# A change to a kernel

A Trainium2 kernel in Tile. Each change is traced through the code before it is run; then its result is given, and at the end why.

## The inputs

From the reference program:

~~~python
D_MODEL = 2048
BATCH = 1
SEQ = 256
DEPTH = 2
GRID_W = 64
CTX_LEN = 256
N_BRANCH = 4
BRANCH_W = 512
HEAD_DIM = 64
NA_HEADS = BRANCH_W // HEAD_DIM
NA_WIN_ROWS = 8
NA_WIN_COLS = 16
POOL_SIZES = (2, 4, 8, 16)
POOL_GROUP = BRANCH_W // len(POOL_SIZES)
GQA_Q_HEADS = BRANCH_W // HEAD_DIM
GQA_KV_HEADS = 2
Q_BLOCK = 128
ROPE_THETA = 10000.0
CONV_WIDTH = 31
EPS = 1e-6
PROJ_PARTS = (
    ("a_k", BRANCH_W), ("a_v", BRANCH_W),
    ("c_k", GQA_KV_HEADS * HEAD_DIM), ("c_v", GQA_KV_HEADS * HEAD_DIM),
    ("a_q", BRANCH_W), ("c_q", BRANCH_W),
    ("a_gate", BRANCH_W), ("b_in", BRANCH_W), ("b_gate", BRANCH_W),
    ("c_gate", BRANCH_W), ("d_glu", 2 * BRANCH_W), ("d_gate", BRANCH_W),
    ("merge", N_BRANCH * D_MODEL),
)
KV_COLS = 2 * BRANCH_W + 2 * GQA_KV_HEADS * HEAD_DIM
IN_COLS = sum(w for _, w in PROJ_PARTS)
kernel_name = "hybrid_parallel_gated_diffusion_block"
_drawn_inputs = setup_inputs
def setup_inputs(seed: int = 0) -> dict:
    key = jax.random.key(seed)
    ks = jax.random.split(key, 24)
    f = jnp.float32
    nrm = lambda k, shape, s: jax.random.normal(k, shape, f) * s
    return {
        "x": nrm(ks[0], (BATCH, SEQ, D_MODEL), 1.0),
        "c": nrm(ks[1], (BATCH, D_MODEL), 1.0),
        "ctx": nrm(ks[2], (BATCH, CTX_LEN, D_MODEL), 1.0),
        "c_ctx": nrm(ks[3], (D_MODEL,), 1.0),
        "w_ada": nrm(ks[4], (DEPTH, D_MODEL, 3 * D_MODEL), D_MODEL ** -0.5),
        "b_ada": nrm(ks[5], (DEPTH, 3 * D_MODEL), 0.01),
        "g_pre": 1.0 + nrm(ks[6], (DEPTH, D_MODEL), 0.05),
        "g_post": 1.0 + nrm(ks[7], (DEPTH, D_MODEL), 0.05),
        "w_in": nrm(ks[8], (DEPTH, D_MODEL, IN_COLS), D_MODEL ** -0.5),
        "na_rpb": nrm(ks[9], (DEPTH, NA_HEADS, 2 * NA_WIN_ROWS - 1, 2 * NA_WIN_COLS - 1), 0.1),
        "pool_w": nrm(ks[10], (DEPTH, len(POOL_SIZES), POOL_GROUP, POOL_GROUP), POOL_GROUP ** -0.5),
        "pool_scale": 1.0 + nrm(ks[11], (DEPTH, BRANCH_W), 0.1),
        "q_norm": 1.0 + nrm(ks[12], (DEPTH, HEAD_DIM), 0.05),
        "k_norm": 1.0 + nrm(ks[13], (DEPTH, HEAD_DIM), 0.05),
        "conv_w": nrm(ks[14], (DEPTH, CONV_WIDTH, BRANCH_W), CONV_WIDTH ** -0.5),
        "conv_b": nrm(ks[15], (DEPTH, BRANCH_W), 0.01),
        "conv_ln_g": 1.0 + nrm(ks[16], (DEPTH, BRANCH_W), 0.05),
        "conv_ln_b": nrm(ks[17], (DEPTH, BRANCH_W), 0.01),
        "conv_pw": nrm(ks[18], (DEPTH, BRANCH_W, BRANCH_W), BRANCH_W ** -0.5),
        "w_branch": nrm(ks[19], (DEPTH, N_BRANCH, BRANCH_W, D_MODEL), BRANCH_W ** -0.5),
        "w_out": nrm(ks[20], (DEPTH, D_MODEL, D_MODEL), D_MODEL ** -0.5),
    }
def setup_inputs(seed=0):
    import zlib
    import numpy as np
    out = dict(_drawn_inputs(seed))
    spreads = {}
    factors = {'b_ada': 3.121,
     'na_rpb': 8.0,
     'q_norm': 8.0,
     'k_norm': 8.0,
     'conv_b': 8.0,
     'conv_ln_g': 2.957,
     'conv_ln_b': 8.0}
    for name, (base, spread) in spreads.items():
        noise = np.random.default_rng([zlib.crc32(name.encode()), seed]).standard_normal(out[name].shape)
        drawn = base * np.exp(spread * noise) if base else spread * noise
        out[name] = __import__('jax').numpy.asarray(drawn.astype(out[name].dtype))
    for name, factor in factors.items():
        out[name] = (out[name] * factor).astype(out[name].dtype)
    return out
~~~

## The kernel

This version passes the check below. Parts that the changes do not touch are left out, as marked.

~~~python
from contextlib import ExitStack
from collections import deque
import numpy as np
import concourse.bass as bass
import concourse.tile as tile
from concourse import mybir
from concourse._compat import with_exitstack
F32 = mybir.dt.float32
F32R = mybir.dt.float32r
AF = mybir.ActivationFunctionType
ALU = mybir.AluOpType
AX = mybir.AxisListType
D = 2048
NK = 16
# ... lines 15 to 41 left out
CST = {}
# ... lines 43 to 48 left out
class Step:
    __slots__ = ("unit", "half", "mm", "post", "pre", "pulls", "again", "cap")
    def __init__(self, unit, half, mm, post=None, pre=None, pulls=("", ""), again=False, cap=1.9):
        self.unit, self.half, self.mm, self.post, self.pre = unit, half, mm, post, pre
        self.pulls, self.again, self.cap = pulls, again, cap
class Unit:
    def __init__(self, src, widths, raw="raw", split="w", keep=False):
        self.src, self.widths, self.keep = src, widths, keep
        self.rpool, self.spool = raw, split
        self.raw = None
        self.hi = {}
        self.lo = {}
class Kernel:
# ... lines 62 to 68 stand in the diff
        self.tc, self.nc, self.a, self.out = tc, tc.nc, a, out
        nc = tc.nc
        self.V, self.S, self.T, self.G = nc.vector, nc.scalar, nc.tensor, nc.gpsimd
        pool = lambda n, b, **k: ctx.enter_context(tc.tile_pool(name=n, bufs=b, **k))
        self.cp = pool("const", 1)
        self.rp = pool("raw", self.NRAW)
        self.hp = pool("whi", self.NHI)
        self.lp = pool("wlo", self.NLO)
# ... lines 77 to 81 left out
        self.units = []
# ... lines 83 to 89 left out
    def u(self, p="u", dt=F32):
        return self.up.tile([128, 512], dt, name=self.nm(p), tag="u")
    def us(self, n, T, p="u", dt=F32):
        if T == 512:
            return [self.u(p, dt)[:, :] for _ in range(n)]
        r = []
        while len(r) < n:
# ... lines 97 to 101 left out
    def sm(self, n):
        return self.sp.tile([128, 64], F32, name=self.nm("sm"), tag="sm")[:, 0:n]
    def const(self, name, w, dt=F32):
        return self.cp.tile([128, w], dt, name=name)
    def defer(self, fn):
        self.dq.append(fn)
    def flush(self):
        q, self.dq = self.dq, []
        for fn in q:
            fn()
# ... lines 112 to 118 left out
    def split(self, hi, lo, src, lag=False):
        self.S.copy(hi, src)
        sub = lambda: self.V.tensor_tensor(lo, src, hi.bitcast(F32), ALU.subtract)
        self.defer(sub) if lag else sub()
    def mm3(self, out, wh, wl, xh, xl, first, last):
        mm = self.T.matmul
        mm(out, wh, xh, start=first, stop=False)
        mm(out, wh, xl, start=False, stop=False)
        mm(out, wl, xh, start=False, stop=last)
    def cst(self, l, name, i=0, n=1):
        o, _ = CST[name]
        return self.cs[:, l * NCST + o + i:l * NCST + o + i + n]
    def rstd(self, src, n, inv):
        V = self.V
        v, s, r, t = (self.sm(n) for _ in range(4))
        V.tensor_scalar(v, src, inv, EPS, ALU.mult, ALU.add)
# ... lines 135 to 141 left out
    def tok_sums(self, acc, T, out):
        accs = acc if isinstance(acc, list) else [acc]
        for j in range(T // 128):
            for i, a in enumerate(accs):
                self.T.matmul(out[:, 2 * j:2 * j + 2], a[:, j * 128:(j + 1) * 128], self.ones[:, 0:2],
                              start=i == 0, stop=i == len(accs) - 1)
    def tok_bcast(self, r, T, out, step=2):
        for j in range(T // 128):
            self.T.matmul(out[:, j * 128:(j + 1) * 128], r[:, step * j:step * j + 1].to_broadcast([128, 128]),
                          self.ident, is_transpose=True)
    def add(self, unit, half, mm, **k):
        if unit not in self.units[-2:]:
            self.units.append(unit)
        self.prog.append(Step(unit, half, mm, **k))
    def later(self, d, fn):
        self.later_q.append([self.j + d, fn])
    def pull(self, q):
        i = 0
        while i < len(q):
# ... lines 161 to 166 left out
            if not light:
                break
        return i > 0
    def need(self, fn, what):
        n = 0
        if not fn():
            self.flush()
        while not fn():
            assert self.pull(self.side) or self.pull(self.back), what
            self.flush()
            n += 1
        if n:
            self.log.append((self.j, what, n))
# ... lines 180 to 197 stand in the diff
            if i >= len(prog) or i > self.j + (self.LOOK if self.j > self.SLOW else 1) or prog[i].unit.raw is None:
                return False
            if prog[i].again or prog[i].unit.spool == "u":
                return True
            return len({(id(p.unit), p.half) for p in prog[self.j:i + 1] if p.unit.spool == "w"}) <= n
        def piece(i, pool, n, dt_op):
            x, h = prog[i].unit, prog[i].half
            w, o = x.widths[h], sum(x.widths[:h])
            if x.spool == "w":
                t = [pool.tile([128, 1024], F32R, name=self.nm(n), tag=n)[:, 0:w]]
            else:
                t = [self.u(n, F32R)[:, 0:512] for _ in range(w // 512)]
            w //= len(t)
            for k, d in enumerate(t):
                dt_op(d, x.raw[:, o + k * w:o + (k + 1) * w], k)
            return t
        def hi_op(i):
# ... lines 215 to 233 stand in the diff
                while nh <= nl or (nh == nl + 1 and ahead(nh, self.NHI)):
                    hi_op(nh)
                    nh += 1
                lo_op(nl)
                nl += 1
            for fn in post:
                fn()
            post = []
            due = [f for f in self.later_q if f[0] <= self.j]
            self.later_q = [f for f in self.later_q if f[0] > self.j]
            for _, fn in due:
                fn()
            if st.pre:
                st.pre()
            hi, lo = st.unit.hi[st.half], st.unit.lo[st.half]
            if st.again or not st.unit.keep:
                del st.unit.hi[st.half], st.unit.lo[st.half]
            if st.unit.spool == "w":
                hi, lo = hi[0], lo[0]
            self.cap = st.cap
            for part in range(2):
                if part:
                    self.flush()
# ... lines 257 to 262 stand in the diff
        for fn in post:
            fn()
        self.flush()
        return self.log
    def setup(self):
        nc, a, V, S = self.nc, self.a, self.V, self.S
        self.cs = self.const("cs", 2 * NCST)
        self.ct = self.const("ct", 32)
        self.ident = self.const("ident", 128)
        self.onesr = self.const("onesr", 128, F32R)
        self.ones = self.const("ones", 128)
        self.perm = self.const("perm", 128)
        self.hsum = self.const("hsum", 50, F32R)
        self.row1 = self.const("row1", 32, F32R)
        self.sx = self.const("sx", 8)
        self.zs = self.const("zs", 8)
# ... lines 279 to 285 stand in the diff
        for k in range(NK):
            t = self.u("x")
            nc.sync.dma_start(t, a["xT"][k])
            self.x.append(t)
        for i, n in enumerate(("ident", "cst", "perm")):
            nc.sync.dma_start(self.cs if n == "cst" else getattr(self, n), a[n])
# ... lines 292 to 305 stand in the diff
            S.activation(t, self.x[k], AF.Square)
            if k:
                V.tensor_tensor(sq, sq, t, ALU.add)
            else:
                sq = t
        st = {}
        def sums():
            p = st["p"] = self.ps()
            self.tok_sums(sq, 512, p)
        def rstd():
            V.tensor_copy(self.sx, st["p"][:, 0:8])
            st["r"] = self.rstd(self.sx, 8, 1.0 / D)
        def bcast():
            p = st["p"] = self.ps()
            self.tok_bcast(st["r"], 512, p)
        def copy():
# ... lines 322 to 335 stand in the diff
            V.tensor_scalar(self.hlf[:, l * 132 + 124:l * 132 + 132], self.cst(l, "ln_g", 0, 8), 0.5, None, ALU.mult)
    def mod_cols(self, l, k, scale, shift):
        ab = self.ab[l].rearrange("p (k c s) -> p k c s", c=2, s=2)
        self.V.tensor_scalar(ab[:, k, 0, :], scale, self.cst(l, "b_scale", k), self.cst(l, "g_pre", k),
                             ALU.add, ALU.mult)
        self.V.tensor_scalar(ab[:, k, 1, :], shift, self.cst(l, "b_shift", k), None, ALU.add)
    def modulate(self, l, k, s, out, xn):
        ab = self.ab[l].rearrange("p (k c s) -> p k c s", c=2, s=2)
        self.S.activation(out, xn, AF.Identity, scale=ab[:, k, 0, s:s + 1], bias=ab[:, k, 1, s:s + 1])
    def startup(self):
        V, S, T = self.V, self.S, self.T
        self.hh, self.hl = [None] * NK, [None] * NK
        def build(k):
            xn = self.x[k]
            for s in range(2):
                self.modulate(0, k, s, xn[:, s * 256:(s + 1) * 256], xn[:, s * 256:(s + 1) * 256])
            hi, lo = self.u("hh", F32R), self.u("hl", F32R)
            self.split(hi, lo, xn, lag=True)
# ... lines 354 to 386 stand in the diff
                    self.later(2 + i, lambda i=i: build(2 * g + i))
            return post
        pk = {}
        def kout(k, h):
            def mm(hi, lo, part):
                for c in (((0, 1), (2, 3)), ((4, 5), (6,)))[h][part]:
                    if k == 0:
                        pk[c] = self.ps("pk")
                    s = slice((c - 4 * h) * 128, (c - 4 * h + 1) * 128)
                    self.mm3(pk[c], hi[:, s], lo[:, s], self.hh[k][0], self.hl[k][0], k == 0, k == 15)
            return mm
        def kpost():
            for c, (n, i) in enumerate(KO[0]):
# ... lines 400 to 409 stand in the diff
                    x = Unit(self.a[f"wk0{h}"][k], [512 - 128 * h], raw="u")
                    self.add(x, 0, kout(k, h), post=kpost if k == 15 and h else None)
                    yield
        ks = add_k()
# ... lines 414 to 420 stand in the diff
    def store(self, l, n, i, p):
        V, S = self.V, self.S
        L = self.L
        T = L["T"] if n not in ("a_k", "a_v", "c_k", "c_v") else 512
        p = p[:, 0:T]
        if n.endswith("_gate"):
            b = n[0]
            t = self.slot(b + "g", i, T)
# ... lines 429 to 443 left out
        else:
            t = self.slot(n, i, T)
            S.copy(t, p)
            L[n, i] = t
    def slot(self, key, i, T, dt=F32):
# ... lines 449 to 455 left out
    def try_gate(self, b, i):
        L = self.L
        if (b, i) in L["gate"] and (b, i) in L["outr"] and (b, i) not in L["done"]:
            t = L["gate"].pop((b, i))
# ... lines 460 to 465 left out
    def proj_mm(self, box, xh, xl, T, half, nk=8):
        def mm(hi, lo, part):
            if half == 0 and part == 0:
                box.append(self.ps("pm"))
            XH, XL = xh(), xl()
            for i in range(part * nk // 2, (part + 1) * nk // 2):
                k = half * nk + i
                s = slice(i * 128, (i + 1) * 128)
                o = 0
                n = len(XH[k])
                for e, (ph, pl) in enumerate(zip(XH[k], XL[k])):
                    w = ph.shape[-1]
                    wh, wl = (hi[:, s], lo[:, s]) if not isinstance(hi, list) else (
                        t[i // 4][:, i % 4 * 128:i % 4 * 128 + 128] for t in (hi, lo))
                    self.mm3(box[0][:, o:o + w], wh, wl, ph, pl, k == 0 and e == 0,
                             k == 2 * nk - 1 and e == n - 1)
                    o += w
        return mm
    def pool_task(self, l):
        L, V, S, T = self.L, self.V, self.S, self.T
# ... lines 486 to 489 left out
        inv = [self.u("inv") for _ in range(2)]
# ... lines 491 to 494 left out
        self.split(ph, pl, pw, lag=True)
# ... lines 496 to 500 left out
        def finish(g, acc):
            d = {}
            def parts():
                d["h"], d["l"] = self.us(1, W, "dh", F32R)[0], self.us(1, W, "dl", F32R)[0]
                self.split(d["h"], d["l"], acc, lag=True)
            def mm():
                d["p"] = self.ps()[:, 0:W]
                s = slice(g * 128, (g + 1) * 128)
                self.mm3(d["p"], ph[:, s], pl[:, s], d["h"], d["l"], True, True)
            def evac():
                o = self.slot("ob", g, W)
                S.activation(o, d.pop("p"), AF.Copy, scale=self.cst(l, "pool_scale", g))
                self.defer(lambda: self.out_ready("b", g, o))
            return deque([lambda: None, parts, lambda: None, lambda: None, mm, evac])
        self.spent = 0
        for g, ksz in enumerate(POOLS):
            src = L.pop(("b_in", g))
            acc = self.us(1, W, "pacc")[0]
            a3 = acc.rearrange("p (s t) -> p s t", s=ns)
            u3 = src.rearrange("p (s t) -> p s t", s=ns)
            V.tensor_copy(acc, src)
            for d in range(-(ksz // 2), ksz - ksz // 2):
                if d == 0:
                    continue
                lo, hi = max(0, -d), min(256, 256 - d)
                V.tensor_tensor(a3[:, :, lo:hi], a3[:, :, lo:hi], u3[:, :, lo + d:hi + d], ALU.add)
# ... lines 527 to 535 left out
            V.tensor_tensor(acc, acc, src, ALU.subtract)
# ... lines 537 to 539 left out
        while any(fins):
            tick()
            yield
    def conv_task(self, l):
        L, V, S, T = self.L, self.V, self.S, self.T
# ... lines 545 to 550 left out
        while self.busy:
            self.pull(self.back)
            yield
        for i in range(4):
            src = L.pop(("du", i))
            acc = self.slot("cacc", i, W)
            a3 = acc.rearrange("p (s t) -> p s t", s=ns)
            u3 = src.rearrange("p (s t) -> p s t", s=ns)
            c = i * TAPS + TAPS // 2
            V.tensor_scalar(acc, src, hlf[:, c:c + 1], self.cst(l, "conv_b", i), ALU.mult, ALU.add)
            for j in range(TAPS):
# ... lines 562 to 564 left out
                lo, hi = max(0, -d), min(256, 256 - d)
                c = i * TAPS + j
                V.scalar_tensor_tensor(a3[:, :, lo:hi], u3[:, :, lo + d:hi + d], hlf[:, c:c + 1], a3[:, :, lo:hi],
# ... lines 568 to 578 left out
        self.split(th, tl, t, lag=True)
# ... lines 580 to 582 left out
        T.matmul(p, self.onesr, th, start=True, stop=False)
        T.matmul(p, self.onesr, tl, start=False, stop=True)
# ... lines 585 to 599 left out
        r = self.rstd(p[:, 0:W // 64], W // 64, 1.0 / 512)
# ... lines 601 to 607 left out
        for i in range(7):
# ... lines 609 to 615 left out
            if 0 <= i - 3 < 4:
                self.split(sh[i - 3], sl[i - 3], accs[i - 3], lag=True)
# ... lines 618 to 625 left out
    def conv_pw(self, l):
        x = Unit(self.a["convpw"][l], [1024, 1024])
        def mm(half):
            def f(hi, lo, part):
                L = self.L
                W = L["T"]
                c = 2 * half + part
                if c == 0:
                    self.need(lambda: "conv" in L, "conv")
                sh, sl = L["conv"]
                p = L["cp", c] = self.ps()[:, 0:W]
                for k in range(4):
                    s = slice((part * 4 + k) * 128, (part * 4 + k + 1) * 128)
                    self.mm3(p, hi[:, s], lo[:, s], sh[k], sl[k], k == 0, k == 3)
            return f
        def post(half):
            def f():
                L = self.L
                for c in (2 * half, 2 * half + 1):
                    o = self.slot("od", c, L["T"])
                    self.S.activation(o, L.pop(("cp", c)), AF.Copy, scale=0.5)
# ... lines 647 to 650 left out
        for half in range(2):
            self.add(x, half, mm(half), post=post(half))
    def attn(self, units):
        n = len(units)
        at = lambda i: units[i] if 0 <= i < n else None
        units[0]["prep"][0]()
        yield
        units[0]["prep"][1]()
# ... lines 659 to 687 left out
    def att_s(self, x):
        q, kd, kl = (x["pair"][n][x["row"] // 64] for n in ("q", "kd", "kl"))
        if x["lat"]:
            ss = [self.ps("s")[:, :] for _ in range(2)]
# ... lines 692 to 700 left out
    def stack(self, src, w):
        r = self.us(2, w, "qs", F32R)
        for h, t in enumerate(r):
            a, b = slice(64 * h, 64 * h + 64), slice(64 - 64 * h, 128 - 64 * h)
            self.S.copy(t[a], src[a])
            self.defer(lambda t=t, a=a, b=b: self.V.tensor_tensor(t[b], src[a], t[a].bitcast(F32), ALU.subtract))
        return r
    def double(self, src):
        kd, kl = [self.u("kd", F32R) for _ in range(2)], [self.u("kl", F32R) for _ in range(2)]
        for h in range(2):
            a, b = slice(64 * h, 64 * h + 64), slice(64 - 64 * h, 128 - 64 * h)
            for o in (a, b):
                self.S.copy(kd[h][o], src[a])
            def low(t=kd[h], a=a, b=b, d=kl[h]):
                for o in (a, b):
                    self.V.tensor_tensor(d[o], src[a], t[a].bitcast(F32), ALU.subtract)
            self.defer(low)
        return kd, kl
    def vstack(self, p3, h):
        t = self.u("vs", F32R)
        t3 = t.rearrange("p (t f) -> p t f", t=4)
        self.split(t3[:, :, 0:64], t3[:, :, 64:128], p3[:, :, h * 64:(h + 1) * 64], lag=True)
        return [t[:, k * 128:(k + 1) * 128] for k in range(4)]
    def att_soft(self, x):
        V, S = self.V, self.S
        ss = x.pop("ss")
        st = x["st"] = self.sm(8)
        b = x["pair"].get("bias") if x["lat"] else None
        P = x["P"] = self.us(2, 512 if x["lat"] else 256, "P")
        for t in range(2):
            if b:
                V.scalar_tensor_tensor(ss[t][:, 0:256], b[x["row"] // 64][:, t * 256:(t + 1) * 256], 8.0,
                                       ss[t][:, 0:256], ALU.mult, ALU.add)
            V.tensor_reduce(st[:, t:t + 1], ss[t], axis=AX.X, op=ALU.max)
            V.tensor_scalar(st[:, 2 + t:3 + t], st[:, t:t + 1], -0.125, None, ALU.mult)
            S.activation(P[t], ss[t], AF.Exp, scale=0.125, bias=st[:, 2 + t:3 + t], accum_out=st[:, 4 + t:5 + t])
    def att_norm(self, x):
        st, P = x.pop("st"), x["P"]
        self.V.reciprocal(st[:, 6:8], st[:, 4:6])
        for t in range(2):
            self.S.activation(P[t], P[t], AF.Copy, scale=st[:, 6 + t:7 + t])
    def att_tr(self, x, c):
        o = 256 * c if x["lat"] else 0
        p = x["pt", c] = self.ps("pt")
        for k in range(2):
            for t in range(2):
                self.T.matmul(p[:, k * 256 + t * 128:k * 256 + t * 128 + 128],
                              x["P"][t][:, o + k * 128:o + (k + 1) * 128], self.ident, is_transpose=True)
        if c:
            del x["P"]
    def att_ev(self, x, c):
        x["th", c], x["tl", c] = self.u("th", F32R), self.u("tl", F32R)
        self.split(x["th", c], x["tl", c], x.pop(("pt", c)), lag=True)
    def att_pv(self, x):
        p = x["o"] = self.ps("o")[:, 0:256]
        vs = x["pair"]["vs"][x["row"] // 64]
# ... lines 757 to 763 left out
    def att_out(self, x):
        b, i = x["out"]
        p = x.pop("o")
# ... lines 767 to 771 left out
        r = slice(x["row"], x["row"] + 64)
        o = 0 if x["lat"] else 256
        t = self.us(1, 256, "oo")[0]
        self.S.copy(t[0:64, :], p[64:128, :])
        def add():
            self.V.tensor_tensor(L[key][r, o:o + 256], p[0:64, :], t[0:64, :], ALU.add)
            L["cnt", b, i] += 1
            if L["cnt", b, i] == 2 * L["T"] // 256:
                self.out_ready(b, i, L.pop(key))
# ... lines 781 to 785 left out
    def units_a(self, l):
# ... lines 787 to 789 left out
        for p in range(4):
            pair = {}
            def prep(p=p, pair=pair):
                pair["bias"] = [self.load_bias(l, 2 * p + h) for h in range(2)]
                pair["q"] = self.stack(L.pop(("a_q", p)), W)
                pair["kd"], pair["kl"] = self.double(L.pop(("a_k", p)))
# ... lines 796 to 800 left out
            for h in range(2):
                for lat in ([True, False] if W == 512 else [True]):
                    r.append(dict(pair=pair, row=64 * h, lat=lat, out=("a", p), prep=f))
                    f = None
        return r
    def tok_major(self, v):
        p = self.ps("vt")
        for t in range(4):
            s = slice(t * 128, (t + 1) * 128)
            self.T.matmul(p[:, s], v[:, s], self.ident, is_transpose=True)
# ... lines 811 to 813 left out
    def attn_c(self, l):
        L, V, S, T = self.L, self.V, self.S, self.T
# ... lines 816 to 818 left out
        he, hexp = [self.u("he") for _ in range(2)], [self.u("hexp", F32R) for _ in range(2)]
        for i in range(2):
            self.nc.sync.dma_start(he[i][0:10, 0:384], self.a["hexp"][i])
        src = [L.pop(("c_k", 0))] + [L.pop(("c_q", i)) for i in range(4)]
# ... lines 823 to 826 left out
        def square(i):
            t = self.us(1, wd[i], "sq")[0]
            S.activation(t, src[i], AF.Square)
            sq[i] = self.us(1, wd[i], "sqh", F32R)[0], self.us(1, wd[i], "sql", F32R)[0]
            self.split(*sq[i], t, lag=True)
        def sums(i):
            for e, t in enumerate(sq.pop(i)):
                T.matmul(ss[0:10, 0:wd[i]], self.hsum[:, 10 * i:10 * i + 10], t, start=i == 0 and e == 0,
                         stop=i == 4 and e == 1)
        for todo in ((0, 1), (2, 3), (4,), ()):
# ... lines 837 to 840 left out
            for i in todo:
                sums(i)
        yield
        v, q, r, h = (self.u("rr") for _ in range(4))
# ... lines 845 to 848 left out
        for i in range(2):
            S.copy(hexp[i][0:10, 0:384], he[i][0:10, 0:384])
# ... lines 851 to 858 left out
        self.split(rh, rl, r, lag=True)
# ... lines 860 to 868 left out
        def norm(i):
            V.scalar_tensor_tensor(src[i], src[i], gs[i], pe.pop(i), ALU.mult, ALU.mult)
        def turn(i):
            p = pr[i] = self.ps("pr")[:, 0:256]
            T.matmul(p, self.perm, src[i][:, 0:256], start=True, stop=True)
        def rope(i):
            t = src[i][:, 0:256]
            z = self.us(1, 256, "rz")[0]
            V.tensor_tensor(z, pr.pop(i), tab[:, 256:512], ALU.mult)
# ... lines 878 to 880 left out
        for i in range(10):
            for d, fn in ((0, expand), (1, norm), (3, turn), (5, rope)):
                if 0 <= i - d < 5:
                    fn(i - d)
            if i == 6:
                kd, kl = self.double(src[0])
            if i == 8:
                vt = self.tok_major(L.pop(("c_v", 0)))
            yield
        vv = [self.vstack(vt.rearrange("p (t f) -> p t f", t=4), g) for g in range(2)]
        src.pop(0)
        yield
        us = []
        for q in range(4):
            g = q // 2
            pair = dict(kd=[kd[g]] * 2, kl=[kl[g]] * 2, vs=[vv[g]] * 2)
            def prep(q=q, pair=pair):
                pair["q"] = self.stack(src[q], W)
                src[q] = None
            f = (prep, lambda: None)
            for h in range(2):
                for lat in ([True, False] if W == 512 else [True]):
                    us.append(dict(pair=pair, row=64 * h, lat=lat, out=("c", q), prep=f))
                    f = None
        yield from self.attn(us)
    def ada_task(self, kind):
        V, T = self.V, self.T
        n, g0, streams, l = {"g0": (4, 0, 2, 0), "ss1": (8, 4, 2, 1), "g1": (4, 12, 1, 1)}[kind]
        todo = [(g, rb) for g in range(n) for rb in range(NK)]
        q = deque()
        def load():
            if todo and todo[0][0] == g:
                rb = todo.pop(0)[1]
                t = self.u("aw")
                self.nc.sync.dma_start(t, self.a["adaD"][g0 + g, rb])
# ... lines 916 to 918 left out
        def finish(g, accs):
            parts = []
            def hi():
                for a in accs:
                    parts.append((self.u("ah", F32R), self.u("al", F32R)))
                    self.split(*parts[-1], a, lag=True)
            def sums():
                nonlocal rows
                if rows is None:
                    rows = self.ps("rows")
                for s, p in enumerate(parts):
                    m = g * streams + s
                    for e, t in enumerate(p):
                        T.matmul(rows[0:16, :], self.row1[:, 15 - m:31 - m], t, start=m + e == 0,
                                 stop=m + 1 == n * streams and e == 1)
            return [hi, lambda: None, lambda: None, sums]
        for g in range(n):
            while self.hold:
                yield
            self.busy = True
# ... lines 939 to 962 left out
        row = self.u("row")
# ... lines 964 to 969 left out
        pc = self.ps()
        for j in range(4):
            T.matmul(pc[:, 16 * j:16 * j + 16], row[0:16, j * 128:(j + 1) * 128], self.ident[0:16, 0:16],
                     is_transpose=True)
# ... lines 974 to 987 left out
    def layer_proj(self, l, parts):
        rate = self.rate
        for n, i in parts:
# ... lines 991 to 1004 left out
            def post(n=n, i=i, box=box):
# ... lines 1006 to 1016 left out
    def values(self, l, g):
        x = Unit(self.a["wv"][4 * l + g], [1024, 1024])
        def mm(half):
            def f(hi, lo, part):
                L = self.L
                k = 4 * g + 2 * half + part
                if k == 0:
                    L["pv"] = [self.ps("pv") for _ in range(4)]
                w = slice(part * 512, part * 512 + 512)
                for t in range(4):
                    n = self.hh[k][0].shape[-1] // 128
                    c = slice(t % n * 128, t % n * 128 + 128)
                    self.mm3(L["pv"][t], self.hh[k][t // n][:, c], self.hl[k][t // n][:, c], hi[:, w], lo[:, w],
                             k == 0, k == NK - 1)
            return f
        def post():
# ... lines 1033 to 1041 left out
        for half in range(2):
            self.add(x, half, mm(half), pulls=self.rate[l, "kv"], post=post if g == 3 and half else None)
    def layer_merge(self, l):
        T = 512 if l == 0 else 256
        V, S = self.V, self.S
# ... lines 1047 to 1049 left out
        for bi, b in enumerate(MORDER[l]):
# ... lines 1051 to 1053 left out
            def begin(b=b, o=o):
# ... lines 1055 to 1058 left out
                for i in range(4):
                    src = L["outr"].pop((nm, i))
# ... lines 1061 to 1064 left out
            def branch(f0, o=o, bp=bp):
                def mm(hi, lo, c):
                    p = self.ps("pb")[:, 0:T]
                    for k in range(4):
                        s = slice((c * 4 + k) * 128, (c * 4 + k + 1) * 128)
                        self.mm3(p, hi[:, s], lo[:, s], o["h"][k], o["l"][k], k == 0, k == 3)
                    bp[f0 + c] = p
# ... lines 1072 to 1086 left out
            for f in range(NK):
                if (bi, f) == CONV_AT[l]:
                    self.conv_pw(l)
                x = Unit(self.a["wm"][self.wi], [1024, 1024])
                self.wi += 1
                box = []
                for half in range(2):
                    self.add(x, half, self.proj_mm(box, xh, xl, T, half),
                             pre=begin if f == 0 and half == 0 else None,
                             post=(lambda f=f, box=box, evac=evac: evac(f, box)) if half and f % 2 else None,
                             pulls=self.rate[l, "m", bi], cap=0.8 if l else 1.9)
                if f % 2 == 0:
                    xb = Unit(self.a["wb"][self.bi], [1024])
                    self.bi += 1
                    self.add(xb, 0, branch(f), pulls=self.rate[l, "m", bi], post=lambda f=f, box=box, evac=evac: evac(f, box))
    def tok_mm(self, box, xs, k0):
        def mm(hi, lo, part):
            k = k0 + part
            if k == 0:
                box.append([self.ps("pm") for _ in range(2)])
            w = slice(part * 512, part * 512 + 512)
            h, l = (x[k] for x in xs())
            for t in range(2):
                c = slice(t * 128, t * 128 + 128)
                self.mm3(box[0][t], h[:, c], l[:, c], hi[:, w], lo[:, w], k == 0, k == NK - 1)
        return mm
    def merge_tok(self):
        V, S = self.V, self.S
        y = self.yt = [[None] * 4 for _ in range(2)]
        self.yh, self.yl = [None] * NK, [None] * NK
        hs = lambda: [[t[0] for t in self.hh], [t[0] for t in self.hl]]
        for bi, b in enumerate(MORDER[1]):
# ... lines 1119 to 1121 left out
            def begin(b=b, o=o):
# ... lines 1123 to 1126 left out
                for i in range(4):
                    src = L["outr"].pop((nm, i))
                    o["h"].append(self.slot("osh" + nm, i, 256, F32R))
                    o["l"].append(self.slot("osl" + nm, i, 256, F32R))
                    self.split(o["h"][i], o["l"][i], src)
            def branch(half, q, o=o):
                def mm(hi, lo, part):
                    k = 2 * half + part
                    if k == 0:
                        q.extend(self.ps("pb") for _ in range(2))
                    w = slice(part * 512, part * 512 + 512)
                    for t in range(2):
                        c = slice(t * 128, t * 128 + 128)
                        self.mm3(q[t], o["h"][k][:, c], o["l"][k][:, c], hi[:, w], lo[:, w], k == 0, k == 3)
                return mm
            def gate(box, ts):
                for p in box.pop():
# ... lines 1144 to 1146 left out
            def evac(F, ts, q, bi=bi):
# ... lines 1148 to 1158 left out
                if bi == 3:
                    for i in range(2):
                        self.later(2 + i, lambda i=i: self.feat_major(F, i))
            for F in range(4):
# ... lines 1163 to 1165 left out
                for e in range(4):
                    x = Unit(self.a["wt"][self.ti], [1024, 1024])
                    self.ti += 1
                    for half in range(2):
                        self.add(x, half, self.tok_mm(box, hs, 4 * e + 2 * half),
                                 pre=begin if F == 0 and e == 3 and half == 0 else None,
                                 post=(lambda box=box, ts=ts, gate=gate: gate(box, ts)) if e == 3 and half else None,
                                 pulls=self.rate[1, "m", bi], cap=0.8)
                x = Unit(self.a["wbt"][4 * bi + F], [1024, 1024])
                for half in range(2):
                    self.add(x, half, branch(half, q), pulls=self.rate[1, "m", bi],
                             post=(lambda F=F, ts=ts, q=q, evac=evac: evac(F, ts, q)) if half else None)
    def feat_major(self, F, i):
        p = self.ps("yt")
        for e in range(2):
            for t in range(2):
                c = (2 * i + e) * 128
                self.T.matmul(p[:, e * 256 + t * 128:e * 256 + t * 128 + 128], self.yt[t][F][:, c:c + 128], self.ident,
                              is_transpose=True)
        h, l = self.u("yh", F32R), self.u("yl", F32R)
        self.split(h, l, p, lag=True)
# ... lines 1187 to 1189 left out
    def out_tok(self):
        V, S = self.V, self.S
        self.zt = [[None] * 4 for _ in range(2)]
# ... lines 1193 to 1196 left out
        def evac(F, box):
            if F == 2:
                t = self.sm(1)
                S.activation(t, self.ones[:, 0:1], AF.Sqrt)
            for t, p in enumerate(box.pop()):
# ... lines 1202 to 1207 left out
        for F in range(4):
            box = []
            for e in range(4):
                x = Unit(self.a["wot"][4 * F + e], [1024, 1024])
                for half in range(2):
                    self.add(x, half, self.tok_mm(box, ys, 4 * e + 2 * half), pulls=("", ""),
                             pre=begin if F == 0 and e == 0 and half == 0 else None,
                             post=(lambda F=F, box=box: evac(F, box)) if e == 3 and half else None)
    def tail_tok(self):
        V = self.V
        ss = self.sm(2)
        for t in range(2):
            V.tensor_reduce(ss[:, t:t + 1], self.zs[:, 4 * t:4 * t + 4], axis=AX.X, op=ALU.add)
        r = self.rstd(ss, 2, 1.0 / D)
# ... lines 1222 to 1226 left out
    def x1_task(self):
        while not self.x1_done:
            yield
        r = [[None] * 4 for _ in range(2)]
        for F in range(4):
            for t in range(2):
                p = self.ps("xt")
                for i in range(4):
                    o = i % 2 * 256 + t * 128
                    self.T.matmul(p[:, i * 128:i * 128 + 128], self.x1[2 * F + i // 2][:, o:o + 128], self.ident,
                                  is_transpose=True)
                yield
                r[t][F] = self.u("xt")
                self.S.copy(r[t][F], p)
        self.x1t = r
    def gate_rows(self, row):
        self.ggb = []
        for F in range(4):
# ... lines 1245 to 1247 left out
            self.T.matmul(p, self.ident[0:16, F:F + 1].to_broadcast([16, 128]), row[0:16, :], start=True, stop=True)
# ... lines 1249 to 1253 left out
    def ysplit(self, l, k):
        T = 512 if l == 0 else 256
        self.yh[k], self.yl[k] = self.slot("yh", k, T, F32R), self.slot("yl", k, T, F32R)
        self.split(self.yh[k], self.yl[k], self.y[l][k], lag=True)
        self.y[l][k] = None
    def layer_out(self, l):
        T = 512 if l == 0 else 256
        S = self.S
        zg = self.zg[l] = [[None] * (NK // 2) for _ in range(2)]
        def begin():
            self.hh = self.hl = None
            self.sums = {}
# ... lines 1266 to 1274 left out
        def evac(f, box, streams):
            p = box.pop()
            if f == 12:
                t = self.sm(1)
# ... lines 1279 to 1284 left out
            if l and f == NK - 1:
                self.sums["last"] = sq
            else:
                self.sum_up("zz", 256 * streams[0], sq)
            for i, s in enumerate(streams):
# ... lines 1290 to 1307 left out
        def steps(x, f, streams, again):
# ... lines 1309 to 1314 left out
            for half in range(2):
                self.add(x, half, self.proj_mm(box, yh, yl, T, half), again=again,
                         pre=begin if f == 0 and half == 0 else None,
                         post=(lambda: evac(f, box, streams)) if half else None,
                         pulls=("s", "s") if again else ("", "b") if l == 0 else ("", ""))
        kept = {}
        for f in range(NK):
            keep = l == 0 and f >= self.KEPT
            x = Unit(self.a["wm"][self.wi], [1024, 1024], keep=keep, split="w" if f == NK - 1 or not keep else "u")
# ... lines 1324 to 1333 left out
    def sum_up(self, key, o, t):
        n = t.shape[-1]
        if key in self.sums:
            a = self.sums[key][:, o:o + n]
            self.defer(lambda: self.V.tensor_tensor(a, a, t, ALU.add))
        else:
            self.sums[key] = t
    def tail0(self):
        V, S = self.V, self.S
        self.new_layer(1)
        zg, sums, G = self.zg[0], self.sums, NK // 2
        self.x1 = [None] * G
        self.hh, self.hl = [[] for _ in range(NK)], [[] for _ in range(NK)]
        two = lambda t: t.rearrange("p (i t) -> p i t", i=2)
        both = lambda r: r.unsqueeze(1).to_broadcast([128, 2, 256])
        def residual(s, g, R):
            x, z = self.u("x1"), zg[s][g]
            V.tensor_tensor(two(z), two(z), both(R), ALU.mult)
            V.tensor_tensor(x, self.xr.pop((g, s)), z, ALU.add)
# ... lines 1353 to 1357 left out
        def build(s, g):
            t = xn.pop((s, g))
# ... lines 1360 to 1362 left out
            hi, lo = self.u("hh", F32R), self.u("hl", F32R)
            self.split(hi, lo, t, lag=True)
            for i in range(2):
                self.hh[2 * g + i].append(hi[:, i * 256:i * 256 + 256])
                self.hl[2 * g + i].append(lo[:, i * 256:i * 256 + 256])
        def lat_task():
            self.need(lambda: "ss1" in self.ada_done, "ada 1")
# ... lines 1370 to 1374 left out
            self.tok_sums(sums["zz"], 256, p)
            self.tok_sums(sums["xz"], 512, p[:, 4:12])
            r = self.rstd(p[:, 0:4], 4, 1.0 / D)
            t = self.sm(4)
# ... lines 1379 to 1382 left out
            r2 = self.rstd(t, 4, 1.0 / D)
# ... lines 1384 to 1403 left out
        def ctx_task():
# ... lines 1405 to 1407 left out
            self.tok_sums(sums["zz"][:, 256:512], 256, p)
            yield
            r = self.rstd(p[:, 0:4], 4, 1.0 / D)
# ... lines 1411 to 1415 left out
            S.copy(R, p[:, 0:256])
            yield
            xs, sq = [], []
            for g in range(G + 2):
# ... lines 1420 to 1426 left out
                if g > 2:
                    V.tensor_tensor(sq[0], sq[0], sq.pop(1), ALU.add)
# ... lines 1429 to 1433 left out
            t = self.sm(4)
            S.copy(t, p[:, 4:8])
            V.tensor_tensor(t, t, p[:, 0:4], ALU.add)
            r = self.rstd(t, 4, 1.0 / D)
# ... lines 1438 to 1443 left out
            S.copy(R2, p[:, 0:256])
# ... lines 1445 to 1456 left out
    def start1(self):
        pk = {}
        def kout(k):
            def mm(hi, lo, part):
                for c in range(4 * part, 4 * part + 4):
                    if k == 0 and c % 2 == 0:
                        pk[c // 2] = self.ps("pk")
                    s = slice(c * 128, (c + 1) * 128)
                    o = pk[c // 2][:, (c % 2) * 256:(c % 2) * 256 + 256]
                    self.mm3(o, hi[:, s], lo[:, s], self.hh[k][0], self.hl[k][0], k == 0 and c % 2 == 0,
                             k == 15 and c % 2 == 1)
            return mm
        def post():
            for c, (n, i) in enumerate(KO[1]):
# ... lines 1471 to 1479 left out
        for g in range(8):
            x = Unit(self.a["wk1"][g], [1024, 1024])
            for half in range(2):
                k = 2 * g + half
                self.add(x, half, kout(k), pre=lambda k=k: pre(k), post=post if k == 15 else None, pulls=("", ""))
    def new_layer(self, l):
        self.L = dict(T=512 if l == 0 else 256, gate={}, outr={}, done=set())
    def build(self):
# ... lines 1488 to 1494 left out
        self.hold = self.busy = False
# ... lines 1496 to 1522 left out
def layout(inp):
# ... lines 1524 to 1530 left out
    for l in range(2):
        sh, sc, ga = np.split(inp["b_ada"][l], 3)
        cw = inp["conv_w"][l].reshape(TAPS, 4, 128).transpose(2, 1, 0).reshape(128, 4 * TAPS)
        cst += [_cols(sc), _cols(sh), _cols(ga), _cols(inp["g_pre"][l]), _cols(inp["g_post"][l]),
# ... lines 1535 to 1543 left out
    a["ada0"] = np.concatenate([ada_cols(0, pair(g)).reshape(4, 4, 128, 512).transpose(0, 2, 1, 3).reshape(4, 128, 2048)
# ... lines 1545 to 1553 left out
    for l in range(2):
        wm.append(_tiles(w_in[l], [col(n, i) for n, i in PROJ[l] if n != "a_v"]))
        for bi, b in enumerate(MORDER[l]):
# ... lines 1557 to 1568 left out
    rows = np.concatenate([np.split(inp["b_ada"][1], 3)[2], inp["g_post"][1]]).reshape(8, 1, 512)
# ... lines 1570 to 1580 left out
    st = np.clip(qc - 8, 0, 48)
    ok = (kc >= st) & (kc < st + 16)
# ... lines 1583 to 1585 left out
    a["ident"] = np.eye(128, dtype=f32)
# ... lines 1587 to 1589 left out
            perm[m + 16, m] = -1.0
        else:
            perm[m - 16, m] = 1.0
    a["perm"] = perm
    hsum = np.zeros((128, 5, 10), f32)
    for i in range(5):
        for h in range(2):
            hsum[64 * h:64 * h + 64, i, h + (2 * i - 2 if i else 8)] = 1.0
# ... lines 1598 to 1603 stand in the diff
    t = np.arange(256)
    freqs = f32(10000.0) ** (-np.arange(16, dtype=f32) / f32(16))
    d = np.arange(128) % 64
    pos = np.where((d < 32)[:, None], (t // 64)[None, :], (t % 64)[None, :]).astype(f32)
    ang = pos * freqs[d % 16][:, None]
    a["rope"] = np.concatenate([np.cos(ang), np.sin(ang)], 1).astype(f32)
    inv = []
    for ksz in POOLS:
        lo = np.clip(t - ksz // 2, 0, 255)
        hi = np.clip(t + ksz - 1 - ksz // 2, 0, 255)
        inv.append(np.tile((f32(1) / (hi - lo + 1).astype(f32))[None, :], (128, 1)))
# ... lines 1615 to 1630 left out
~~~

## The check

Each version is built for the chip and then run in the instruction-level simulator with its race detector on. The run must end, and the outputs must be finite and agree with the reference within bounds. A version can fail by a data race, a semaphore race, a deadlock, NaN or inf, wrong values, a read of memory that it has not written, or a refusal by the build. The simulator fills memory that was never written with NaN and refuses most reads of bytes that still belong to an earlier tile. Tile gives a tile its slot at its first write; tiles of one tag take their slots in the order in which the code first writes them, while other ready work may be reordered; a deadlock over slots is found when the kernel is built.

## Change 1, to the kernel above

~~~diff
--- before.py
+++ after.py
@@ -62,7 +62,8 @@
     NU = 73
     NRAW = 3
     NHI, NLO, LOOK = 4, 3, 3
-    SLOW = 12
+    NF = 6
+    SLOW = 6
     KEPT = 14
     EARLY = (6, 14)
     def __init__(self, ctx, tc, a, out):
@@ -180,18 +181,27 @@
     def raw_dma(self, i):
         x = self.units[i]
         n = sum(x.widths)
+        if x.rpool == "f":
+            x.raw = [self.u("aw") for _ in range(4)]
+            for k, t in enumerate(x.raw):
+                self.nc.sync.dma_start(t, x.src[:, k * 512:k * 512 + 512])
+            return
         x.raw = self.u("raw") if x.rpool == "u" else self.rp.tile([128, 2048], F32, name=self.nm("raw"), tag="raw")
         self.nc.sync.dma_start(x.raw[:, 0:n], x.src)
     def run(self):
         self.log = []
         prog = self.prog
         left = {id(x): len(x.widths) for x in self.units}
-        nd, nh, nl, busy = 3, 0, 0, 3
+        nd, nh, nl, busy, full = 4, 0, 0, 0, 4
         post = []
         def dmas():
-            nonlocal nd, busy
-            while nd < len(self.units) and (self.units[nd].rpool == "u" or busy < self.NRAW):
-                busy += self.units[nd].rpool != "u"
+            nonlocal nd, busy, full
+            while nd < len(self.units):
+                p = self.units[nd].rpool
+                if p == "raw" and busy == self.NRAW or p == "f" and full == self.NF:
+                    break
+                busy += p == "raw"
+                full += p == "f"
                 self.raw_dma(nd)
                 nd += 1
         def ahead(i, n):
@@ -215,19 +225,26 @@
             x, h = prog[i].unit, prog[i].half
             if prog[i].again:
                 return
+            if x.rpool == "f":
+                x.hi[h] = x.raw
+                return
             x.hi[h] = piece(i, self.hp, "wh", lambda d, r, k: self.S.copy(d, r))
         def lo_op(i):
             nonlocal busy
             x, h = prog[i].unit, prog[i].half
             if prog[i].again:
                 return
+            if x.rpool == "f":
+                x.lo[h] = None
+                return
             x.lo[h] = piece(i, self.lp, "wl", lambda d, r, k: self.V.tensor_tensor(
                 d, r, x.hi[h][k].bitcast(F32), ALU.subtract))
             left[id(x)] -= 1
             if not left[id(x)]:
-                busy -= x.rpool != "u"
+                busy -= x.rpool == "raw"
                 dmas()
         self.setup()
+        dmas()
         for self.j, st in enumerate(prog):
             self.flush()
             while ahead(nl, self.NLO) or nl <= self.j:
@@ -257,6 +274,9 @@
                 for c in st.pulls[part]:
                     self.pull(self.side if c == "s" else self.back)
                 st.mm(hi, lo, part)
+            if st.unit.rpool == "f":
+                full -= 1
+                dmas()
             if st.post:
                 post.append(st.post)
         self.flush()
@@ -279,7 +299,7 @@
         self.ab = [self.const(f"ab{l}", 64) for l in range(2)]
         self.gg = [self.const(f"gg{l}", 32) for l in range(2)]
         self.sc = self.const("sc", 32)
-        self.sc4 = self.const("sc4", 64, F32R)
+        self.sel = self.const("sel", 2)
         self.hlf = self.const("hlf", 2 * (4 * TAPS + 8))
         nc.sync.dma_start(self.ct, a["cT"])
         self.x = []
@@ -292,14 +312,15 @@
             self.raw_dma(i)
         hsum = self.u("heads")
         nc.sync.dma_start(hsum[:, 0:96], a["hsum"])
+        self.raw_dma(3)
         V.memset(self.ones, 1.0)
         th = self.sm(32)
         S.activation(th, self.ct, AF.Tanh, scale=0.5)
         V.scalar_tensor_tensor(self.sc, th, 1.0, self.ct, ALU.add, ALU.mult)
         V.tensor_scalar(self.sc, self.sc, 0.5, None, ALU.mult)
-        s4 = self.sc4.rearrange("p (n h) -> p n h", h=2)
-        V.tensor_copy(s4[:, :, 0], self.sc)
-        V.tensor_tensor(s4[:, :, 1], self.sc, s4[:, :, 0].bitcast(F32), ALU.subtract)
+        self.scz = self.u("scz")
+        V.memset(self.scz, 0.0)
+        V.tensor_copy(self.scz.rearrange("p (n c) -> p n c", c=32)[:, :, 0:2], self.sc.rearrange("p (n c) -> p n c", c=2))
         sq = None
         for k in range(NK):
             t = self.u("sq")
@@ -322,14 +343,15 @@
             self.R = self.u("R")
             S.copy(self.R, st.pop("p"))
         self.j = 0
-        for i, fn in zip((0, 2, 4, 5), (sums, rstd, bcast, copy)):
+        for i, fn in zip((0, 1, 2, 3), (sums, rstd, bcast, copy)):
             self.later(i, fn)
         V.tensor_copy(self.onesr, self.ones)
-        self.later(4, lambda: self.setup_consts(hsum))
+        self.later(2, lambda: self.setup_consts(hsum))
     def setup_consts(self, hsum):
         V = self.V
         V.tensor_copy(self.hsum, hsum[:, 0:50])
         V.tensor_copy(self.row1, hsum[:, 64:96])
+        V.tensor_copy(self.sel, hsum[:, 50:52])
         for l in range(2):
             V.tensor_scalar(self.cst(l, "b_scale", 0, 16), self.cst(l, "b_scale", 0, 16), 1.0, None, ALU.add)
             V.tensor_scalar(self.hlf[:, l * 132:l * 132 + 124], self.cst(l, "conv_w", 0, 124), 0.5, None, ALU.mult)
@@ -354,33 +376,30 @@
             self.hh[k], self.hl[k] = [hi[:, :]], [lo[:, :]]
             self.x[k] = None
         pa = {}
-        def ada(g, q, half):
-            def mm(hi, lo, i):
-                if q == 0 and half == 0 and i == 0:
+        def ada(g, q):
+            def mm(hi, lo, part):
+                if part:
+                    return
+                if q == 0:
                     pa[g] = self.ps("pa")
-                rb = 4 * q + 2 * half + i
-                w = self.sc4[:, 4 * rb:4 * rb + 4]
-                T.matmul(pa[g][0:4, :], w, hi[i], start=rb == 0, stop=False)
-                T.matmul(pa[g][0:4, :], w, lo[i], start=False, stop=rb == 15)
+                for i in range(4):
+                    rb = 4 * q + i
+                    T.matmul(pa[g][32 * i:32 * i + 32, :], self.scz[:, 32 * rb:32 * rb + 32], hi[i], start=q == 0,
+                             stop=q == 3)
             return mm
         def ada_post(g):
             def post():
                 row = self.u("row")
-                S.copy(row[0:4, :], pa.pop(g)[0:4, :])
+                S.copy(row, pa.pop(g))
                 def cols():
                     pc = self.ps()
                     for j in range(4):
-                        T.matmul(pc[:, 4 * j:4 * j + 4], row[0:4, j * 128:(j + 1) * 128], self.ident[0:4, 0:4],
-                                 is_transpose=True)
+                        T.matmul(pc[:, 2 * j:2 * j + 2], row[:, j * 128:(j + 1) * 128], self.sel, start=True, stop=True)
                     for i in range(2):
                         V.tensor_tensor(self.x[2 * g + i], self.x[2 * g + i], self.R, ALU.mult)
                     def mods():
-                        t = self.sm(16)
-                        V.tensor_copy(t, pc[:, 0:16])
-                        t4 = t.rearrange("p (j s h) -> p j s h", s=2, h=2)
-                        V.tensor_tensor(t4[:, :, :, 0], t4[:, :, :, 0], t4[:, :, :, 1], ALU.add)
                         for i in range(2):
-                            self.mod_cols(0, 2 * g + i, t4[:, 2 * i, :, 0], t4[:, 2 * i + 1, :, 0])
+                            self.mod_cols(0, 2 * g + i, pc[:, 4 * i:4 * i + 2], pc[:, 4 * i + 2:4 * i + 4])
                     self.defer(mods)
                 self.later(1, cols)
                 for i in range(2):
@@ -400,10 +419,8 @@
                 self.store(0, n, i, pk[c])
             self.side.append(self.pool_task(0))
         def add_ada(g, q):
-            x = Unit(self.a["ada0"][4 * g + q], [1024, 1024], split="u")
-            for half in range(2):
-                last = q == 3 and half == 1
-                self.add(x, half, ada(g, q, half), post=ada_post(g) if last else None)
+            x = Unit(self.a["ada0"][4 * g + q], [2048], raw="f", split="u")
+            self.add(x, 0, ada(g, q), post=ada_post(g) if q == 3 else None)
         def add_k():
             for k in range(NK):
                 for h in range(2):
@@ -414,7 +431,7 @@
         for g in range(8):
             for q in range(4):
                 add_ada(g, q)
-                for _ in range((0, 1, 0, 3)[q] if g else 0):
+                for _ in range(((0, 0, 0, 0), (0, 0, 1, 3), (0, 1, 1, 2))[min(g, 2)][q]):
                     next(ks)
         for _ in ks:
             pass
@@ -1598,6 +1615,8 @@
     a["hsum"] = np.zeros((128, 96), f32)
     a["hsum"][:, 0:50] = hsum.reshape(128, 50)
     a["hsum"][:, 64 + 15] = 1.0
+    for i in range(2):
+        a["hsum"][i::32, 50 + i] = 1.0
     hexp = np.zeros((10, 768), f32)
     hexp[:, 0:640] = hsum.transpose(2, 1, 0).reshape(10, 640)
     a["hexp"] = hexp.reshape(10, 2, 384).transpose(1, 0, 2)
~~~

### Trace

1. The diff, hunk by hunk.
   - Constants: `NF = 6`, and `SLOW` goes from 12 to 6.
   - `raw_dma`/`run`: a new `"f"` unit loads four `u`-tag tiles of [128,512]. Counters become `nd=4`, `busy=0`, `full=4`.
   - `hi_op`/`lo_op`: an `"f"` unit hands over its raw list as `hi`, with `lo` None. `dmas()` also runs after setup and after each `"f"` step.
   - `setup`: `sc4` goes; `sel` [128,2] and `scz` (a `u` tile) arrive; a fourth `raw_dma` is added.
   - Timers: sums/rstd/bcast/copy at 0,1,2,3, and `setup_consts` at 2, which also fills `sel`.
   - `ada`: F32 matmuls into four 32-partition strips of one bank; `cols` sums the strips through `sel`; `mods` reads `pc` directly.
   - Program order: one step per ada unit instead of two, with new K-step counts per `g`.
   - `layout`: `hsum` columns 50 and 51 get ones at rows i::32.

2. Does `scz` hold the right weights? `V.memset(self.scz, 0.0)` covers 512 columns, which is 16 blocks of 32. The copy puts `sc` (16 by 2) into columns 0 and 1 of each block. For rb=0 the slice is 0:32, for rb=7 it is 224:256, for rb=15 it is 480:512. Every byte is written before the first matmul, so the weights are sound.

3. Can the four strips clear each other's partial sums? Strip i writes partitions 32i..32i+31 with `start=q == 0`. The Trainium skill's PSUM page says a first matmul clears bits over the bank times the quadrants it writes. Strip i has a quadrant to itself, so q=0 of strip 3 leaves strip 0 alone. Each strip sums rb=i, 4+i, 8+i, 12+i. All 128 rows are written, since the 30 spare columns are zero weights. `S.copy(row, pa.pop(g))` therefore reads only written words.

4. Does `sel` add the strips correctly? Rows 0,32,64,96 have a one in column 0 and rows 1,33,65,97 in column 1. So `pc[:, 2j+s]` is the sum over the four strips for stream s. The repeated `start=True` clears bits, but no group of two matmuls is open. The former scale index j=2i becomes columns 4i:4i+2, and shift j=2i+1 becomes 4i+2:4i+4. These match, and VectorE may read PSUM with its scalars in SBUF.

5. Are `sel` and `R` ready? The g=0 steps are 0..3. The post of step 3 runs in iteration 4, so `cols` is due at 5. `setup_consts` runs at 2 and `R` is written at 3. Both precede the read.

6. Can the `"f"` counter starve a step? Units 0..3 give full=4; the call after setup adds units 4 and 5, and unit 6 stops at 6. After step 0 full is 5, so unit 6 loads, then unit 7 (a K unit), and unit 8 stops. Loads stay ahead of the step that needs them. The `u`-tag slot total of 73 cannot be formed from the printed lines.

7. Is each `hh[k]`, `hl[k]` built before the K step that reads it? In iteration j the order is: `self.flush()`, conversions, the posts of step j-1, the due entries of `later_q`, then part 0, then a flush only `if part:`, then part 1. The post of step q=3 at index s runs at s+1 and calls `self.later(2 + i, ... build(2 * g + i))`, so the builds come at s+3 and s+4. `build` ends with `self.split(hi, lo, xn, lag=True)`, which writes `hi` at once but only defers the write of `lo`.

8. First trips. g=1 with (0,0,1,3): q0=4, q1=5, q2=6, k0h0=7, q3=8, k0h1=9, k1 at 10 and 11. g=0 has s=3, so builds of 0 and 1 come at 6 and 7. The `lo` of 0 is flushed in the middle of iteration 6, before step 7. k1 at 10 is also safe. g=1 has s=8, so builds of 2 and 3 come at 11 and 12.

9. Middle trips. g=2 with (0,1,1,2): q0=12, q1=13, k2h0=14, q2=15, k2h1=16, q3=17, k3 at 18 and 19. Builds 4 and 5 come at 20 and 21; k4h0 follows g=3's q0=20 and q1=21, so it is at 22. There is a margin of two iterations, because the next group's q0 and q1 stand in between.

10. Last trip. g=7 starts at 12+8·5=52: q0=52, q1=53, k12h0=54, q2=55, k12h1=56, q3=57, k13h0=58, k13h1=59. That makes 4+6·4=28 K steps. `for _ in ks` appends the last four at 60..63, with k14h0 at 60 and no ada step in between. The post of 57 runs in iteration 58, so `build(14)` is due at 60 and `build(15)` at 61.

11. Does anything flush inside iteration 60 before part 0? The flush at its top precedes `build(14)`. The K step has no `pre` and its pulls are the default `("", "")`. So `st.mm(hi, lo, 0)` runs at once: `mm(out, wh, xl, ...)` reads `self.hl[14][0]` for c=0 and 1. The subtraction that writes it is still in `self.dq` and is only issued by the flush before part 1. In code order the read precedes the tile's first write, and the tile has no slot at that point. Nothing can make the matmul wait for a write traced later.

12. Did the former order avoid this? There, a group had 12 steps with its last ada step at relative 8, its post at 9, `build(14)` at 11 and k14h0 at 12. The flush at the top of 12 wrote `lo`. Shortening the group to 8 with q3 at relative 5 puts the build at 8, the very index of k14h0. k15h0 at 62 remains safe, since its build is at 61.

13. Weighing: the weights, strips, selector and early timers hold. The read of `hl[14]` before its first write is fixed by the step numbering and does not depend on a schedule. The likeliest report is a read of a tile that was not yet written. The forecast is a failure by an unwritten read.

Verdict before the run: it reads memory that it has not written, or goes out of bounds (chance of passing: 6 in 100).

### Result

The version read memory that it had not written, or went out of bounds.

~~~text
RuntimeError: Attempt to read data for sbuf tensor hl329_1302 (id: 325) accessed memory that's potentially conflicting with
  - aw234_868 (line 92, id: 237)
~~~

## Trying a fix

Steps 10 and 11 already found this fault. The message's `hl329_1302` (id 325) is an `hl` tile; it is taken for that of `build(14)`, read in iteration 60 before its first write, while its bytes still conflict with the loaded tile `aw234_868` (id 237).

~~~diff
--- before.py
+++ after.py
@@ -373,5 +373,5 @@
                 self.modulate(0, k, s, xn[:, s * 256:(s + 1) * 256], xn[:, s * 256:(s + 1) * 256])
             hi, lo = self.u("hh", F32R), self.u("hl", F32R)
-            self.split(hi, lo, xn, lag=True)
+            self.split(hi, lo, xn, lag=k != 14)
             self.hh[k], self.hl[k] = [hi[:, :]], [lo[:, :]]
             self.x[k] = None
~~~

In iteration 60 the due entry `build(14)` now issues both the copy and the subtraction before part 0, so the matmul follows the write of `hl`. `build(15)` at 61 is still flushed before 62, and earlier groups have their margin. Order and tile count stay otherwise; only one first write moves forward by half a step, so a slot deadlock over the 73 is unlikely. A fault hidden in left-out code is the main remaining risk. Chance of passing: 87 in 100.

The patched version passed the check.

The pass confirms that the unlagged write of `lo` in `build(14)` removes the refused read, so the message did concern that tile; the patched version was not run on a chip. The patch cures the fault. It gives up the lag of one subtraction and leaves the step order alone. Moving the last q = 3 step one index earlier is another place to mend: by the step numbers `build(14)` would then come at 59, with the flush under `if part:` before its reader. The slot fit is shown only by the build.

## Why change 1 failed

The rule, from the code: a lagged `lo` is usable only after the next flush. Before the change `build(14)` ran one iteration before its reader, so the flush under `if part:` lay between them.

The product would be at risk on a chip too: engines synchronise only through semaphores by the Trainium skill's overview, and no wait can order this read behind a later-traced write, so stale bytes could enter it (not run).

The trace in hindsight. The forecast was right, and by the true cause. Steps 10 and 11 decided it. One sentence of step 12 is false: the flush under `if part:` in the middle of relative iteration 11 had already written `lo`, before the flush at the top of 12; its conclusion stands. Step 6 left the slot total of the `u` tag open, and the message does not speak to it; the pass of the patched version shows that the allocation fits there.

To carry over. When steps in a software schedule are merged or moved, recount for every group, and above all for the last, where no filler step follows, that each lagged write is flushed before the iteration part that reads it.
